# A change to a kernel

A Trainium2 kernel in raw Bass. Each change is traced through the code before it is run; then its result is given, and at the end why.

## The inputs

From the reference program:

~~~python
D_MODEL = 2048
BATCH = 1
SEQ = 256
DEPTH = 1
D_INNER_A = 3 * D_MODEL // 2
HEAD_DIM_A = 64
N_HEADS_A = D_INNER_A // HEAD_DIM_A
N_GROUPS_A = 8
HEADS_PER_GROUP = N_HEADS_A // N_GROUPS_A
D_STATE_A = 128
CONV_A = 4
CHUNK = 256
CONV_DIM_A = D_INNER_A + 2 * N_GROUPS_A * D_STATE_A
D_S5 = D_MODEL // 2
S5_GROUP = 16
N_GROUPS_S5 = D_S5 // S5_GROUP
S5_STATE = 64
D_FF = 256 * ((8 * D_MODEL // 3 + 255) // 256)
CONV_FFN = 3
EPS = 1e-6
DT_MIN = 1e-3
DT_MAX = 1e-1
EIG_MAX = -1e-4
IN_COLS = D_INNER_A + CONV_DIM_A + N_HEADS_A + D_S5 + 2 * D_MODEL
kernel_name = "hybrid_ssd_s5_gated_convffn"
~~~

The reference program's inputs, by name, type and shape:

~~~text
x: float32 [1, 256, 2048]
norm_mix_w: float32 [1, 2048]
w_in: float32 [1, 2048, 13360]
conv_a_w: float32 [1, 4, 5120]
conv_a_b: float32 [1, 5120]
dt_bias: float32 [1, 48]
a_log: float32 [1, 48]
d_a: float32 [1, 48]
norm_a_w: float32 [1, 3072]
w_proj_a: float32 [1, 3072, 2048]
s5_lam_re: float32 [1, 64, 64]
s5_lam_im: float32 [1, 64, 64]
s5_log_dt: float32 [1, 64]
s5_b_re: float32 [1, 64, 64, 16]
s5_b_im: float32 [1, 64, 64, 16]
s5_c_re: float32 [1, 64, 16, 64]
s5_c_im: float32 [1, 64, 16, 64]
s5_d: float32 [1, 1024]
w_s5_glu: float32 [1, 1024, 4096]
w_out: float32 [1, 2048, 2048]
norm_ffn_w: float32 [1, 2048]
w_up: float32 [1, 2048, 11264]
conv_ffn_w: float32 [1, 3, 11264]
conv_ffn_b: float32 [1, 11264]
w_down: float32 [1, 5632, 2048]
norm_final_w: float32 [2048]
~~~

## The kernel

This version passes the check below. Parts that the changes do not touch are left out, as marked.

~~~python
import math
from contextlib import ExitStack
import numpy as np
import concourse.bass as bass
from concourse import mybir
F32, F32R, I32 = mybir.dt.float32, mybir.dt.float32r, mybir.dt.int32
ALU, ACTF = mybir.AluOpType, mybir.ActivationFunctionType
ds = bass.ds
P = 128
L = 256
D_MODEL, D_INNER, D_S5, D_FF = 2048, 3072, 1024, 5632
HEADS, GROUPS = 48, 8
HPG = HEADS // GROUPS
# ... lines 14 to 20 left out
ML = L + P
# ... lines 22 to 37 left out
class Tally:
    def __init__(self, eng, sem):
        self.eng, self.sem, self.n, self.i, self.per, self.start = eng, sem, 0, None, 0, 0
    def enter(self, i, per, first=0):
        self.i, self.per, self.first, self.start = i, per, first, self.n
    def leave(self, turns):
        assert self.n - self.start == self.per, f"{self.n - self.start} steps in a turn, not {self.per}"
        self.i, self.n = None, self.start + (turns - self.first) * self.per
    def begun(self, ins):
        ins.then_inc(self.sem, 1)
        self.n += 1
    def hold(self, but=0):
        n = self.n - but
        self.eng.wait_ge(self.sem, n if self.i is None else self.i * self.per + (n - self.first * self.per))
    def done(self, ins):
        self.begun(ins)
        self.hold()
def build_program(nc, a, out):
    ctx = ExitStack()
    with ctx:
        base = nc.sbuf_base + -nc.sbuf_base % 64
        room = nc.sbuf_usable_end - base
        K = 1024
# ... lines 61 to 85 left out
        bz = at("bz", [P, 2, P], F32, 138 * K)
# ... lines 87 to 99 left out
        W = 176 * K
        dec = [at(f"dec{k}", [P, HALF, ML], F32, W + k * 4608) for k in range(2)]
        xst = at("xst", [P, TPG, L], F32, W + 9216)
        xtok = at("xtok", [P, 2, HPG * 64], F32, W + 12288)
        cbm = at("cbm", [P, ML], F32, W + 15360)
        mask = at("mask", [P, ML], F32, W + 16896)
        mask_in = at("mask_in", [P, ML], F32, W + 18432)
        ident = at("ident", [P, P], F32, W + 19968)
        dtt = at("dtt", [P, 2, HEADS], F32, W + 20480)
        dtx, dte, dtd = (at(n, [P, L], F32, k * K) for n, k in (("dtx", 126), ("dte", 127), ("dtd", 124)))
        dtw = at("dtw", [P, 3, L], F32, 152 * K)
# ... lines 111 to 113 left out
        C = W + 21 * K
# ... lines 115 to 120 left out
        rs = at("rs", [P, L], F32, C + 8832)
        sq = at("sq", [P, 2, L], F32, 185 * K)
        sqacc = at("sqacc", [P, 2, L], F32, 187 * K)
        ones = at("ones", [P, P], F32, C + 9856)
        s5k = at("s5k", [P, 2, S5T], F32, C + 10368)
        dtp = at("dtp", [P, 3], F32, C + 10624)
        scr = nc.dram_tensor("decay_rows", (HEADS, L), F32).ap()
        psum = ctx.enter_context(nc.psum_tensor("psum", [P, 8, 512], F32))
        BU = [psum[:, 6:8, 0:L], psum[:, 4:6, L:2 * L]]
        YS5 = psum[:, 5, 0:L]
# ... lines 131 to 137 stand in the diff
        parm_in, s5_in, h_in, out_done, scr_w = map(sem, ("parm_in", "s5_in", "h_in", "out_done", "scr_w"))
        dec_in = [sem("dec_in0"), sem("dec_in1")]
# ... lines 140 to 152 stand in the diff
            sem, ("ubs_ready", "ncz_ready", "bu_used", "modulus_ready", "ubx_in", "ubx0_in"))
        th_ready, sincos, bu_ready, ang_ready, tab_ready, x5_ready, y5_ready, cz_ready, y5_out, y5_gelu, y5_hi, y5_lo = map(
            sem, ("th_ready", "sincos", "bu_ready", "ang_ready", "tab_ready", "x5_ready", "y5_ready", "cz_ready",
                  "y5_out", "y5_gelu", "y5_hi", "y5_lo"))
        tap_ready = sem("tap_ready")
        z_done, conv_done, xbc_done, staged, cb_ready, xp_ready, scan_ready, exp_ready, m_ready, y_ready = map(
            sem, ("z_done", "conv_done", "xbc_done", "staged", "cb_ready", "xp_ready", "scan_ready", "exp_ready",
                  "m_ready", "y_ready"))
        ns_free = sem("ns_free")
        ysum_ready, yz_ready, ysq_ready, yns_ready, yrs_ready, yv_ready, yhi_ready, ylo_ready = map(
            sem, ("ysum_ready", "yz_ready", "ysq_ready", "yns_ready", "yrs_ready", "yv_ready", "yhi_ready", "ylo_ready"))
        ga_sig, gb_sig, glu_sig, m_sum, m_hi, m_lo, conv2_done, silu2_done, f_sum, f_hi, f_lo = map(
            sem, ("ga_sig", "gb_sig", "glu_sig", "m_sum", "m_hi", "m_lo", "conv2_done", "silu2_done", "f_sum",
# ... lines 166 to 169 left out
        def sums(g, half):
            b = 2 * (g % 2)
            return psum[:, b:b + 2, half * L:half * L + L]
        @block.sync
        def _(sp):
            for c in range(4):
                sp.dma_start(xin[:, 4 * c:4 * c + 4, :], a["x"][:, 4 * c:4 * c + 4, :]).then_inc(x_in[c], 16)
                if c == 0:
                    sp.dma_start(parm[:, 0:KT], a["parm"][:, 0:KT]).then_inc(parm_in, 16)
                sp.dma_start(raw[:, c, :], a["w_u"][c]).then_inc(w_in[c], 16)
                if c == 1:
                    sp.dma_start(s5in[:, :, :], a["s5_lam"]).then_inc(s5_in, 16)
            sp.dma_start(dtp[0:HEADS, 0:2], a["dtp"]).then_inc(dtp_in, 16)
            for name in list(PHASES)[1:]:
                groups, quads, per = PHASES[name]
                if name == "zx":
                    sp.dma_start(parm[:, KT:], a["parm"][:, KT:]).then_inc(parm_rest, 16)
                    sp.dma_start(craw[:, :, :, :], a["s5_c"]).then_inc(c_in, 16)
                    sp.wait_ge(u_ready, 1)
                    sp.wait_ge(vlo_ready, 1)
                    for to, frm in ((0, 64), (64, 0)):
                        sp.dma_start(ubx0[to:to + 64, :], ub[frm:frm + 64, 0, :]).then_inc(ubx0_in, 16)
                with sp.Fori(0, groups // per) as i:
                    for j in range(per * quads):
# ... lines 194 to 199 stand in the diff
            for c in range(4):
                sp.wait_ge(v_ready, 4 + c + 1)
                sp.dma_start(out[:, 4 * c:4 * c + 4, :], vn[:, 4 * c:4 * c + 4, :]).then_inc(out_done, 16)
            sp.wait_ge(out_done, 64)
        @block.gpsimd
        def _(pool):
# ... lines 206 to 212 stand in the diff
                        row = 32 * at_r + 16 * g
                        pool.dma_start(bz[row:row + 16, k, 64 * g:64 * g + 64],
                                       a["s5_b"][ds(blk * 8 + (2 * r + g), 1), :, k, :]
                                       .rearrange("o c n -> (o c) n")).then_inc(b_in[r], 16)
            def swap_u(blk):
                for to, frm in ((0, 64), (64, 0)):
                    pool.dma_start(ubx[to:to + 64, :], ub[frm:frm + 64, ds(blk, 1), :]
                                   .rearrange("p o n -> p (o n)")).then_inc(ubx_in, 16)
            def load_decay(g, half):
                rows = scr[ds(g * HPG + half * HALF, HALF), :]
                for lo, off in ((0, 0), (P, L)):
# ... lines 224 to 231 stand in the diff
            nc.gpsimd.iota(iotai[:, :], pattern=[[1, L]], base=0, channel_multiplier=0).then_inc(const_ready, 1)
            step.done(nc.gpsimd.memset(ident[:, :], 0.0))
            nc.gpsimd.affine_select(out=ident[:, :], in_=ident[:, :], compare_op=ALU.not_equal, fill=1.0, base=0,
                                    pattern=[[-1, P]], channel_multiplier=1).then_inc(const_ready, 1)
            for m, keep in ((mask, ALU.is_gt), (mask_in, ALU.is_ge)):
                step.done(nc.gpsimd.memset(m[:, :], 1.0))
                for off, width in ((0, L), (L, P)):
                    nc.gpsimd.affine_select(out=m[:, off:off + width], in_=m[:, off:off + width], compare_op=keep,
                                            fill=0.0, base=0, pattern=[[1, width]],
                                            channel_multiplier=-1).then_inc(const_ready, 1)
            def both(to, x, c, y, op0, op1):
                step.done(G.tensor_scalar(s5p[:, 20, :], x, c, None, op0))
                step.done(G.tensor_tensor(to, s5p[:, 20, :], y, op1))
            def horner(to, x, coefs):
                step.done(G.tensor_scalar(to, x, coefs[0], None, ALU.mult))
                for c in coefs[1:]:
                    both(to, to, c, x, ALU.add, ALU.mult)
            def mul(to, x, y, op=ALU.mult):
                step.done(G.tensor_tensor(to, x, y, op))
# ... lines 251 to 257 stand in the diff
            mul(s[15], lam_im, lam_im)
            G.tensor_tensor(s[14], s[14], s[15], ALU.add).then_inc(s5_square, 1)
            step.done(G.tensor_scalar(s[1], s5in[:, 2, :], -87.0, 88.0, ALU.max, ALU.min))
            step.done(G.tensor_scalar(s[2], s[1], LOG2E, MAGIC, ALU.mult, ALU.add))
            step.done(G.tensor_scalar(s[2], s[2], MAGIC, None, ALU.subtract))
            both(s[1], s[2], -LN2_HI, s[1], ALU.mult, ALU.add)
            both(s[1], s[2], -LN2_LO, s[1], ALU.mult, ALU.add)
            horner(s[3], s[1], [1.0 / math.factorial(k) for k in range(7, 0, -1)])
            step.done(G.tensor_scalar(s5i[:, :], s[2], 127.0, 8388608.0, ALU.add, ALU.mult))
            both(s[4], s[3], 1.0, s5i[:, :].bitcast(F32), ALU.add, ALU.mult)
            mul(s[6], lam_im, s[4])
            step.done(G.tensor_scalar(s[6], s[6], 1.0 / (2 * math.pi), None, ALU.mult))
            step.done(G.tensor_scalar(s[7], s[6], MAGIC, None, ALU.add))
            step.done(G.tensor_scalar(s[7], s[7], MAGIC, None, ALU.subtract))
            mul(s[6], s[6], s[7], ALU.subtract)
            G.tensor_scalar(angle, s[6], 0.5, -0.5, ALU.min, ALU.max).then_inc(th_ready, 1)
            mul(s[5], s[0], s[4])
            step.done(G.tensor_scalar(s[5], s[5], -88.0, 1.0 / 256, ALU.max, ALU.mult))
            horner(s[8], s[5], [1.0 / math.factorial(k) for k in range(6, 0, -1)])
            for _ in range(8):
                both(s[8], s[8], 2.0, s[8], ALU.add, ALU.mult)
            G.tensor_scalar(modulus, s[8], 1.0, None, ALU.add).then_inc(modulus_ready, 1)
            pool.wait_ge(modulus_ready, 1)
            pool.wait_ge(sincos, 2)
            both(s[11], s[10], 2.0, s[10], ALU.mult, ALU.mult)
# ... lines 283 to 304 stand in the diff
            mul(s[16], s[16], s[17], ALU.add)
            mul(s[16], s[16], s[15])
            mul(s[18], s[13], s[0])
            mul(s[19], s[12], lam_im)
            mul(s[18], s[18], s[19], ALU.subtract)
            mul(s[18], s[18], s[15])
            def wide(k):
                return s5p[:, k:k + 1, :].rearrange("p o j -> p j o").to_broadcast([P, S5T, 16])
            cr, ci, t0, t1 = craw[:, 0], craw[:, 1], ctmp[:, 0], ctmp[:, 1]
            pool.wait_ge(c_in, 16)
            mul(t0, cr, wide(16))
            mul(t1, ci, wide(18))
            mul(cfold[:, 0], t0, t1, ALU.subtract)
            mul(t0, cr, wide(18))
            mul(t1, ci, wide(16))
            step.done(G.tensor_scalar(t0, t0, -1.0, None, ALU.mult))
            G.tensor_tensor(cfold[:, 1], t0, t1, ALU.subtract).then_inc(s5p_ready, 1)
            def fill_c(blk):
                for g in range(2):
                    rows, at_g = slice(64 * g, 64 * g + 64), slice(16 * g, 16 * g + 16)
                    G.tensor_copy(cz[rows, :, :, at_g], cfold[rows, :, ds(blk * 4, 4), :]
                                  .rearrange("p c r n -> p r c n")).then_inc(cz_ready, 1)
                    pool.wait_ge(cz_ready, blk * 2 + (g + 1))
# ... lines 328 to 334 stand in the diff
                pool.wait_ge(bu_ready, i * 2 + 2)
                G.tensor_copy(ubs[:, :], ub[:, ds(i + 1, 1), :].rearrange("p o n -> p (o n)")).then_inc(ubs_ready, 1)
                swap_u(i + 1)
                load_b(i + 1, 2)
# ... lines 339 to 346 stand in the diff
            load_decay(0, 1)
            with pool.Fori(0, GROUPS - 1) as i:
                for half in range(2):
                    pool.wait_ge(y_ready, i * 2 + (half + 1))
                    load_decay(i + 1, half)
            pool.wait_ge(unit_used, UNIT0["out"])
            pool.dma_start(h[:, :, :], a["x"]).then_inc(h_in, 16)
            for n in range(2):
# ... lines 355 to 357 left out
                with pool.Fori(0, 8 - n) as i:
                    pool.wait_ge(sqacc_ready, i + (9 * n + 1))
                    pool.wait_ge(sq_ready, i + (8 * n + 1))
                    nc.gpsimd.tensor_tensor(sqacc[:, :, :], sqacc[:, :, :], sq[:, :, :],
                                            ALU.add).then_inc(sqacc_ready, 1)
        @block.scalar
        def _(act):
            step = Tally(act, act_step)
            fn = nc.scalar.activation
            def split_hi(n, ahead=0):
# ... lines 368 to 371 left out
                fn(whi[:, s, :], raw[:, s, :], ACTF.Copy).then_inc(hi_ready, 1)
            def take_hsum(g, end, gi=0, ui=0):
# ... lines 374 to 377 left out
                fn(hsum[:, tiles, :], sums(g, 1)[:, tiles, :], ACTF.Copy).then_inc(hsum_ready, 1)
            def root(count, to, nth):
                fn(rs[:, :], NS, ACTF.Ln, bias=EPS, scale=1.0 / count).then_inc(ns_free, 1)
                act.wait_ge(ns_free, nth)
                fn(rs[:, :], rs[:, :], ACTF.Exp, scale=-0.5).then_inc(to, 1)
            def phase(name):
                groups, quads, per = PHASES[name]
                return groups // per, per, quads, UNIT0[name], GROUP0[name]
            def squares(c):
                act.wait_ge(x_in[c], 16)
                fn(xsq[:, c], xin[:, 4 * c:4 * c + 4, :], ACTF.Square).then_inc(xsq_ready, 1)
            def weighed_hi(c):
                act.wait_ge(x_in[c], 16)
# ... lines 391 to 396 stand in the diff
                split_hi(c)
            for c in range(3):
                squares(c)
                split_hi(4 + c)
            squares(3)
            split_hi(7)
            take_hsum(0, 4)
            def group_hsum(name, i, r):
                _, per, quads, u0, g0 = phase(name)
                take_hsum(g0 + r, u0 + (r + 1) * quads, i * per, i * (per * quads))
            def normed_hi(c):
                act.wait_ge(v_ready, c + 1)
                fn(act16[:, 4 * c:4 * c + 4, 0:L], xin[:, 4 * c:4 * c + 4, :], ACTF.Copy).then_inc(vhi_ready, 1)
# ... lines 410 to 414 left out
            for r in range(1, 4):
                for j in range(4):
                    split_hi(UNIT0["u"] + r * 4 + j)
                    if r == 1 and j == 0:
                        act.wait_ge(dtp_in, 16)
                        fn(dtp[0:HEADS, 2:3], dtp[0:HEADS, 1:2], ACTF.Exp).then_inc(dt_exp, 1)
                        act.wait_ge(dt_in, 1)
                        fn(dte[0:HEADS, :], dte[0:HEADS, :], ACTF.Exp).then_inc(dt_exp, 1)
                    if r == 2 and j == 3:
                        act.wait_ge(th_ready, 1)
                        fn(s5p[:, 9, :], s5k[:, 0, :], ACTF.Sin, scale=TWO_PI).then_inc(sincos, 1)
                        fn(s5p[:, 10, :], s5k[:, 0, :], ACTF.Sin, scale=TWO_PI / 2).then_inc(sincos, 1)
# ... lines 427 to 432 left out
            act.wait_ge(parm_rest, 16)
            def angles(tile):
                f = s5k[:, 0, ds(tile, 1)]
                step.begun(fn(ang[:, 0, :], iota[:, :], ACTF.Identity, scale=f))
                step.done(fn(ang[:, 1, :], iota[:, :], ACTF.Identity, scale=f, bias=0.25))
                fn(angm[:, :, :], ang[:, :, :], ACTF.Identity, bias=MAGIC).then_inc(angm_ready, 1)
            def sines(k, count):
                act.wait_ge(ang_ready, count)
                fn(tab[k][:, :, :], ang[:, :, :], ACTF.Sin, scale=-TWO_PI).then_inc(tab_ready, 1)
            def group_tap(name, i, r):
# ... lines 443 to 447 left out
                for t in range(2):
# ... lines 449 to 452 left out
                    ins = fn(to.rearrange("p o n -> p (o n)"), cpad[:, t, 3:3 + L], ACTF.Identity,
                             scale=col("conv_a_w", q * 4 + 3), bias=col("conv_a_b", q))
                ins.then_inc(tap_ready, 1)
            def group_silu(name, i, r):
# ... lines 457 to 459 left out
                if name == "zx" and r % 2 == 0:
                    act.wait_ge(sum_ready, i * per + (g0 + r + 1))
                    to = zx[:, ds(i * 4 + r, 2), 0, :]
                    fn(to, to, ACTF.Silu).then_inc(z_done, 1)
                elif name == "zx":
# ... lines 465 to 467 left out
                    fn(to, to, ACTF.Silu).then_inc(xbc_done, 1)
                else:
                    act.wait_ge(conv_done, i * per + (12 + r + 1))
                    to = bc[:, ds(i * 4 + r, 1), :, :].rearrange("p o c n -> p (o c) n")
                    fn(to, to, ACTF.Silu).then_inc(xbc_done, 1)
            def minus_c(blk, start):
                if start:
                    act.wait_ge(s5p_ready, 1)
                else:
                    act.wait_ge(y5_ready, blk)
                for g in range(2):
                    rows = slice(64 * g, 64 * g + 64)
                    fn(ncz[rows, :, 16 * g:16 * g + 16], cfold[rows, 0, ds(blk * 4, 4), :], ACTF.Copy,
                       scale=-1.0).then_inc(ncz_ready, 1)
            def mixer_turn(name, i, blk, prev):
                _, per, quads, u0, g0 = phase(name)
                start = prev[0] == "u"
                for r in range(per):
# ... lines 486 to 491 left out
                    if r >= 2 or not start:
                        act.wait_ge(x5_ready, blk * 4 + (r - 1))
                    sines(r % 2, blk * 4 + (r + 1))
                    hi(1)
                    group_tap(*before)
                    if not last:
                        act.wait_ge(tab_ready, blk * 4 + (r + 1))
                        angles(blk * 4 + (r + 1))
                    if r == 2:
                        minus_c(blk, start)
# ... lines 502 to 504 left out
            act.wait_ge(u_ready, 1)
            fn(ubs[:, :], ub[:, 0, :], ACTF.Copy).then_inc(ubs_ready, 1)
# ... lines 507 to 510 left out
            with act.Fori(1, 6) as i:
# ... lines 512 to 519 left out
            def group_hi(g):
                act.wait_ge(yv_ready, g + 1)
                fn(y_hl[:, ds(g * TPG, TPG), 0:L], zx[:, ds(g * TPG, TPG), 1, :], ACTF.Copy).then_inc(yhi_ready, 1)
            def gate_turn(i, prev):
# ... lines 524 to 526 left out
                def decay(half):
                    act.wait_ge(scan_ready, i * 2 + (half + 1))
                    fn(dec[half][:, :, :], dec[half][:, :, :], ACTF.Exp).then_inc(exp_ready, 1)
                def stage():
                    fn(bst[:, :], bc[:, ds(i, 1), 0, :].rearrange("p o n -> p (o n)"), ACTF.Copy).then_inc(staged, 1)
                    fn(xst[:, :, :], zx[:, ds(i * TPG, TPG), 1, :], ACTF.Copy).then_inc(staged, 1)
                if prev is None:
# ... lines 534 to 558 left out
                if prev is not None:
# ... lines 560 to 564 left out
                fn(zx[:, ds(i * TPG, TPG), 0, :], zx[:, ds(i * TPG, TPG), 1, :], ACTF.Square).then_inc(ysq_ready, 1)
# ... lines 566 to 568 left out
            with act.Fori(1, GROUPS) as i:
                gate_turn(i, i - 1)
            def proj_turn(i):
                _, per, quads, u0, g0 = phase("proj")
                start = isinstance(i, int)
                for r in range(per):
                    for j in range(quads):
# ... lines 576 to 580 left out
                        if j == 3:
# ... lines 582 to 584 left out
                            fn(to, to, ACTF.Sigmoid).then_inc(ga_sig, 1)
                    if start and r == 1:
                        fn(ub[:, :, :], ub[:, :, :], ACTF.Gelu_apprx_tanh).then_inc(y5_gelu, 1)
                    take_hsum(g0 + r, u0 + (r + 1) * quads, i * per, i * (per * quads))
                    if start and r == 1:
                        act.wait_ge(y5_gelu, 1)
                        act.wait_ge(ylo_ready, 8)
                        fn(yb_hl[:, :, 0:L], ub[:, :, :], ACTF.Copy).then_inc(y5_hi, 1)
            proj_turn(0)
            with act.Fori(1, 4) as i:
                proj_turn(i)
            def glu_sigmoid(g):
                act.wait_ge(sum_ready, g + (GROUP0["glu"] + 1))
                fn(tsum[:, 1, :], tsum[:, 1, :], ACTF.Sigmoid).then_inc(glu_sig, 1)
            def merged_hi(g):
                act.wait_ge(m_sum, g + 1)
                fn(act16[:, ds(g, 1), 0:L], gates[:, ds(g, 1), :], ACTF.Copy).then_inc(m_hi, 1)
            def glu_turn(i, r, prev):
                _, per, quads, u0, g0 = phase("glu")
                to = gates[:, ds(i * 2 + (16 + r), 1), :]
                fn(to, to, ACTF.Sigmoid).then_inc(gb_sig, 1)
                split_hi(u0 + r * 2 + RING, i * 4)
                if prev is not None:
                    glu_sigmoid(prev)
                split_hi(u0 + r * 2 + 1 + RING, i * 4)
                if prev is not None:
# ... lines 611 to 614 left out
            with act.Fori(1, 8) as i:
# ... lines 616 to 619 left out
            def weighed_h_hi(g):
                act.wait_ge(hw_ready, g + 1)
                act.nop(nofuse=True)
                fn(nw[:, ds(g * 2, 2), 0:L], hw[:, :, :], ACTF.Copy).then_inc(hwhi_ready, 1)
            def residual_phase(name, n, i, r, prev=None, last=False):
                groups, quads, per = PHASES[name]
                u0, g0 = UNIT0[name], GROUP0[name]
                for j in range(quads):
                    if not (last and r == per - 1 and j >= quads - RING):
                        split_hi(u0 + r * quads + j + RING, i * (per * quads))
                    if prev is not None and j == 1:
# ... lines 631 to 634 left out
                fn(sq[:, :, :], h[:, ds(i * (2 * per) + 2 * r, 2), :], ACTF.Square).then_inc(sq_ready, 1)
            residual_phase("out", 0, 0, 0)
            residual_phase("out", 0, 0, 1, 0)
            with act.Fori(1, 4) as i:
# ... lines 639 to 641 left out
            def ff_silu(g):
                act.wait_ge(conv2_done, g + 1)
                fn(tsum[:, 0, :], tsum[:, 0, :], ACTF.Silu).then_inc(silu2_done, 1)
            def ff_hi(g, skip=0):
                act.wait_ge(f_sum, g + 1)
                fn(ff[:, ds(g + skip, 1), 0:L], tsum[:, 0:1, :], ACTF.Copy).then_inc(f_hi, 1)
            def up_turn(i, r, prev, skip=0):
                _, per, quads, u0, g0 = phase("up")
                for j in range(4):
                    split_hi(u0 + r * 4 + j + RING, i * 8)
                    if prev is not None and j == 0:
                        ff_silu(prev)
                    if prev is not None and j == 2:
                        ff_hi(prev, skip)
                    if prev is None and j == 2:
# ... lines 657 to 661 left out
            with act.Fori(1, 8) as i:
# ... lines 663 to 666 left out
            with act.Fori(9, 22) as i:
# ... lines 668 to 677 left out
        def _(dve):
# ... lines 679 to 684 left out
            def add_halves(to, g, gi=0):
                dve.wait_ge(hsum_ready, gi + (g + 1))
                tiles = slice(0, 1 if g == GROUP0["dt"] else 2)
                V.tensor_tensor(to, sums(g, 0)[:, tiles, :], hsum[:, tiles, :], ALU.add).then_inc(sum_ready, 1)
            def wide_rs(n):
                return rs[:, :].rearrange("p (o n) -> p o n", o=1).to_broadcast([P, n, L])
            def horner(to, x, coefs):
                step.done(V.tensor_scalar(to, x, coefs[0], None, ALU.mult))
                for c in coefs[1:]:
                    step.done(V.scalar_tensor_tensor(to, to, c, x, ALU.add, ALU.mult))
            def mul(to, x, y, op=ALU.mult):
                step.done(V.tensor_tensor(to, x, y, op))
            def weighed_lo(c):
                dve.wait_ge(xwhi_ready, c + 1)
                for k in range(4 * c, 4 * c + 4):
                    ins = V.scalar_tensor_tensor(nw[:, k, L:2 * L], xin[:, k, :], col("norm_mix", k), nw[:, k, 0:L],
# ... lines 701 to 709 left out
            mul(xsq[:, 1], xsq[:, 1], xsq[:, 2], ALU.add)
            split_lo(6)
            dve.wait_ge(xsq_ready, 4)
            V.tensor_tensor(xsq[:, 1], xsq[:, 1], xsq[:, 3], ALU.add).then_inc(xsq_sum, 1)
            split_lo(7)
            def dt_inputs():
                dve.wait_ge(sum_ready, GROUP0["dt"] + 1)
                dve.wait_ge(rs_ready, 1)
                mul(tsum[:, 0, :], tsum[:, 0, :], rs[:, :])
                dve.wait_ge(dtp_in, 16)
                x = dtx[0:HEADS, :]
                step.done(V.tensor_scalar(x, tsum[0:HEADS, 0, :], dtp[0:HEADS, 0:1], None, ALU.add))
                V.scalar_tensor_tensor(dte[0:HEADS, :], x, -1.0, x, ALU.mult, ALU.min).then_inc(dt_in, 1)
            def dt_inverse():
                dve.wait_ge(dt_exp, 2)
                dve.wait_ge(iota_ready, 1)
                step.done(V.tensor_scalar(dtd[0:HEADS, :], dte[0:HEADS, :], 2.0, None, ALU.add))
                V.reciprocal(dtd[0:HEADS, :], dtd[0:HEADS, :]).then_inc(dt_inv, 1)
            def normed(c):
                for k in range(4 * c, 4 * c + 4):
                    ins = V.scalar_tensor_tensor(xin[:, k, :], xin[:, k, :], col("norm_mix", k), rs[:, :],
                                                 ALU.mult, ALU.mult)
                ins.then_inc(v_ready, 1)
            def normed_lo(c):
                dve.wait_ge(vhi_ready, c + 1)
                k = slice(4 * c, 4 * c + 4)
                V.tensor_tensor(act16[:, k, L:2 * L], xin[:, k, :], act16[:, k, 0:L], ALU.subtract).then_inc(vlo_ready, 1)
# ... lines 737 to 740 left out
            def u_scaled(r):
                dve.wait_ge(sum_ready, u_group(r) + 1)
                to = ub[:, 2 * r:2 * r + 2, :]
                V.tensor_tensor(to, to, wide_rs(2), ALU.mult).then_inc(u_ready, 1)
# ... lines 745 to 776 left out
            lo(14)
            normed_lo(3)
            lo(15)
            def phase(name):
                groups, quads, per = PHASES[name]
                return groups // per, per, quads, UNIT0[name], GROUP0[name]
            sin2, cos2 = [[tab[b][:, k:k + 1, :].to_broadcast([P, 2, L]) for b in range(2)] for k in range(2)]
            def s5_fractions(count):
# ... lines 785 to 798 stand in the diff
                step.hold()
                V.tensor_tensor(sx[:, 0, :], rot1[:, 0, :], rot2[:, 1, :], ALU.add).then_inc(bu_used, 1)
                step.begun(V.tensor_tensor(sx[:, 1, :], rot1[:, 1, :], rot2[:, 0, :], ALU.subtract))
            def s5_scan(tile):
                step.hold()
                m = s5k[:, 1, ds(tile, 1)].to_broadcast([P, L])
                for k in range(2):
                    step.begun(V.tensor_tensor_scan(sx[:, k, :], m, sx[:, k, :], 0.0, ALU.mult, ALU.add))
# ... lines 807 to 810 left out
            def conv_pair(to, tile, taps, w, b, ready, tap_done=False):
                for k in range(taps - (2 if tap_done else 1), -1, -1):
                    off = 3 - (taps - 1) + k
                    for t in range(2):
                        src, q = cpad[:, t, off:off + L], tile + t
                        if k == taps - 1:
                            ins = V.tensor_scalar(to[t], src, col(w, q * taps + k), col(b, q), ALU.mult, ALU.add)
                        else:
                            if not (tap_done and k == taps - 2):
                                step.hold(but=1)
                            ins = V.scalar_tensor_tensor(to[t], src, col(w, q * taps + k), to[t], ALU.mult, ALU.add)
# ... lines 822 to 824 left out
            def s5_out(blk):
                dve.wait_ge(y5_ready, blk + 1)
                to = ub[:, ds(blk, 1), :].rearrange("p o n -> p (o n)")
                V.scalar_tensor_tensor(to, to, col("s5_d", blk), YS5, ALU.mult, ALU.add).then_inc(y5_out, 1)
# ... lines 829 to 857 left out
            def mixer_turn(name, i, blk, prev):
                _, per, quads, u0, g0 = phase(name)
                start = prev[0] == "u"
                for r in range(per):
                    def lo(j):
                        split_lo(u0 + r * quads + j + RING, i * (per * quads))
                    before = (name, i, r - 1) if r else prev
                    last = name == "bc" and i == 1 and r == per - 1
# ... lines 866 to 872 stand in the diff
                    if r == 1 and start:
                        dve.wait_ge(scr_w, 16)
                    s5_scan(tile)
                    lo(2)
                    cpad_free(*before)
                    if r == 0 and not start:
                        s5_out(blk - 1)
                    s5_turn_on(r)
                    if not last:
                        s5_fractions(blk * 4 + (r + 2))
                    lo(3)
            s5_fractions(1)
            dve.wait_ge(modulus_ready, 1)
            dve.wait_ge(parm_rest, 16)
            mixer_turn("zx", 0, 0, ("u", 0, 2))
            with dve.Fori(1, 6) as i:
# ... lines 889 to 893 left out
            def group_norm(g):
                dve.wait_ge(yrs_ready, g + 1)
                for k in range(TPG):
                    x = zx[:, ds(g * TPG + k, 1), 1, :].rearrange("p o n -> p (o n)")
                    ins = V.scalar_tensor_tensor(x, x, col("norm_a", g * TPG + k), rs[:, :], ALU.mult, ALU.mult)
# ... lines 899 to 904 left out
            def gate_turn(i, prev):
# ... lines 906 to 908 left out
                def scan(half):
                    dve.wait_ge(dec_in[half], i * 32 + 32)
                    for k in range(HALF):
                        ins = V.tensor_tensor_scan(dec[half][:, k, :], dec[half][:, k, :], mask[:, :], 0.0,
                                                   ALU.add, ALU.mult)
                    ins.then_inc(scan_ready, 1)
                def blocks(half):
                    dve.wait_ge(exp_ready, i * 2 + (half + 1))
                    V.tensor_tensor(dec[half][:, :, :], dec[half][:, :, :],
                                    cbm[:, :].rearrange("p (o n) -> p o n", o=1).to_broadcast([P, HALF, ML]),
                                    ALU.mult).then_inc(m_ready, 1)
                def tokens():
# ... lines 921 to 926 stand in the diff
                            XP[k].rearrange("p (h n) -> p h n", h=HPG),
                            dtt[:, k, ds(i * HPG, HPG)].rearrange("p (h o) -> p h o", o=1).to_broadcast([P, HPG, 64]),
                            ALU.mult)
                    step.done(ins)
                if prev is None:
                    lo(0)
                    group_sums("bc", 1, 3)
                    scan(0)
# ... lines 935 to 959 left out
                if prev is None:
# ... lines 961 to 963 left out
                for k in range(TPG):
                    x = zx[:, ds(i * TPG + k, 1), 1, :].rearrange("p o n -> p (o n)")
                    ins = V.scalar_tensor_tensor(x, x, col("d_a", i * TPG + k), YY[k], ALU.mult, ALU.add)
                step.done(ins)
# ... lines 968 to 972 left out
                mul(t[0], t[0], t[1], ALU.add)
                V.tensor_tensor(t[0], t[0], t[2], ALU.add).then_inc(ysum_ready, 1)
# ... lines 975 to 977 left out
            with dve.Fori(1, GROUPS) as i:
# ... lines 979 to 981 left out
            def proj_turn(i):
                _, per, quads, u0, g0 = phase("proj")
                start = isinstance(i, int)
                for r in range(per):
# ... lines 986 to 995 left out
                    mul(to, tsum[:, :, :], to)
# ... lines 997 to 999 left out
            with dve.Fori(1, 4) as i:
# ... lines 1001 to 1003 left out
            def merge(g):
                gb, ga = gates[:, ds(g + 16, 1), :], gates[:, ds(g, 1), :]
                dve.wait_ge(glu_sig, g + 1)
                mul(tsum[:, 0, :], tsum[:, 0, :], tsum[:, 1, :])
                mul(tsum[:, 0:1, :], tsum[:, 0:1, :], gb)
                V.tensor_tensor(ga, ga, tsum[:, 0:1, :], ALU.add).then_inc(m_sum, 1)
# ... lines 1010 to 1013 left out
            def glu_turn(i, r, prev):
                _, per, quads, u0, g0 = phase("glu")
                split_lo(u0 + r * 2 + RING, i * 4)
                if prev is not None:
                    merge(prev)
                split_lo(u0 + r * 2 + 1 + RING, i * 4)
                if prev is not None:
# ... lines 1021 to 1024 left out
            with dve.Fori(1, 8) as i:
# ... lines 1026 to 1047 left out
            def residual_phase(name, i, r, prev=None, last=False):
                groups, quads, per = PHASES[name]
                u0, g0 = UNIT0[name], GROUP0[name]
                for j in range(quads):
                    if not (last and r == per - 1 and j >= quads - RING):
                        split_lo(u0 + r * quads + j + RING, i * (per * quads))
                    if prev is not None and j == 0:
# ... lines 1055 to 1058 left out
                    if prev is not None and j == 2 and name == "out":
# ... lines 1060 to 1063 left out
                mul(hg, hg, hsum[:, :, :], ALU.add)
                V.tensor_tensor(hg, sums(g0 + r, 0), hg, ALU.add).then_inc(sum_ready, 1)
            residual_phase("out", 0, 0)
            residual_phase("out", 0, 1, 0)
            with dve.Fori(1, 4) as i:
# ... lines 1069 to 1082 left out
            def up_turn(i, r, prev, skip=0):
                _, per, quads, u0, g0 = phase("up")
                for j in range(4):
                    split_lo(u0 + r * 4 + j + RING, i * 8)
                    if prev is not None and j == 1:
                        ff_product(prev)
                    if prev is not None and j == 3:
# ... lines 1090 to 1093 left out
                mul(cpad[:, :, 3:3 + L], cpad[:, :, 3:3 + L], wide_rs(2))
# ... lines 1095 to 1097 left out
            with dve.Fori(1, 8) as i:
# ... lines 1099 to 1104 left out
            with dve.Fori(9, 22) as i:
# ... lines 1106 to 1121 left out
        def _(pe):
            mm = nc.tensor.matmul
            def unit(name, r, q, act, i=0):
# ... lines 1125 to 1130 left out
                for k in range(4):
                    row = 4 * q + k
                    x = act[:, row + (KT if name == "down" and row >= KT else 0), :]
                    first, last = q == 0 and k == 0, q == quads - 1 and k == 3
# ... lines 1135 to 1137 left out
                    for t in tiles:
                        mm(psum[:, b + t, :], whi[:, s, cols(t)], x, start=first, stop=False)
                    for t in tiles:
                        ins = mm(psum[:, b + t, L:2 * L], wlo[:, s, cols(t)], x[:, 0:L], start=False, stop=last)
                ins.then_inc(unit_used, 1)
            def ones_sum(parts):
                for k, x in enumerate(parts):
                    ins = mm(NS, ones[:, :], x, start=k == 0, stop=k == len(parts) - 1)
                return ins
            pe.wait_ge(const_ready, 1)
            for k in range(24):
                mm(WARM, ones[:, :], ones[:, :], start=True, stop=True)
# ... lines 1150 to 1152 left out
            for q in range(4):
                unit("dt", 0, q, nw)
            pe.wait_ge(xsq_ready, 1)
            for k in range(4):
                mm(NS, ones[:, :], xsq[:, 0, k, :], start=k == 0, stop=False)
            pe.wait_ge(xsq_sum, 1)
            for k in range(4):
                ins = mm(NS, ones[:, :], xsq[:, 1, k, :], start=False, stop=k == 3)
            ins.then_inc(ns_ready, 1)
# ... lines 1162 to 1181 stand in the diff
                    pe.wait_ge(ubx_in, blk * 32)
                for k, u in enumerate((ubs, ubx0 if first else ubx)):
                    for j in (r, r + 1):
                        rows = slice(32 * (j ^ 2 * k), 32 * (j ^ 2 * k) + 32)
                        ins = mm(BU[j % 2][:, k, :], bz[rows, k, :], u[rows, :], start=True, stop=True)
                ins.then_inc(bu_ready, 1)
            def s5_products(blk):
                pe.wait_ge(cz_ready, blk * 2 + 2)
                pe.wait_ge(ncz_ready, blk * 2 + 2)
                pe.wait_ge(x5_ready, blk * 4 + 4)
# ... lines 1192 to 1196 left out
            def mixer_turn(name, i, blk, prev):
                for r in range(4):
                    for q in range(4):
                        if prev is None and r == 0:
                            pe.wait_ge(vlo_ready, q + 1)
                        unit(name, r, q, act16, i)
                        if q == 0 and r % 2 == 0:
                            s5_drive(blk, r, prev is None)
                        if q == 1 and r == 0 and prev is not None:
                            s5_products(prev)
            mixer_turn("zx", 0, 0, None)
            with pe.Fori(1, 6) as i:
                mixer_turn("zx", i, i, i - 1)
            with pe.Fori(0, 2) as i:
# ... lines 1211 to 1214 left out
            def gate_turn(i, prev):
                def heads(half):
                    pe.wait_ge(m_ready, i * 2 + (half + 1))
                    for k in range(HALF):
                        hd = half * HALF + k
                        y = YY[hd // 2][64 * (hd % 2):64 * (hd % 2) + 64]
                        x = slice(64 * hd, 64 * hd + 64)
                        mm(y, xtok[:, 0, x], dec[half][:, k, 0:L], start=True, stop=False)
                        ins = mm(y[:, P:L], xtok[:, 1, x], dec[half][:, k, L:ML], start=False, stop=True)
                    ins.then_inc(y_ready, 1)
                unit("gate", 0, 0, act16, i)
                if prev is not None:
                    unit("gate", 0, 1, act16, i)
                    group_squares(prev)
                else:
                    unit("gate", 0, 1, act16, i)
                    unit("gate", 0, 2, act16, i)
                    s5_products(7)
                    unit("gate", 0, 3, act16, i)
                    pe.wait_ge(y5_out, 8)
                pe.wait_ge(staged, i * 2 + 2)
# ... lines 1236 to 1241 stand in the diff
                ins.then_inc(xp_ready, 1)
                if prev is not None:
                    unit("gate", 0, 2, act16, i)
                    unit("gate", 0, 3, act16, i)
                unit("gate", 1, 0, act16, i)
                if prev is None:
                    for q in range(1, 4):
                        unit("gate", 1, q, act16, i)
# ... lines 1250 to 1253 left out
                if prev is not None:
# ... lines 1255 to 1257 left out
            with pe.Fori(1, GROUPS) as i:
                gate_turn(i, i - 1)
            def plain_turn(name, i, src, ready=None, need=None):
                groups, quads, per = PHASES[name]
                for r in range(per):
                    for q in range(quads):
                        if ready is not None and r == 0:
                            pe.wait_ge(ready, need(q))
                        unit(name, r, q, src, i)
                        if name == "proj" and ready is not None and r == 0 and q == 0:
                            group_squares(GROUPS - 1)
                        if name == "up" and ready is not None and r == 0 and q == 2:
                            pe.wait_ge(sqacc_ready, 9)
                            ones_sum([sqacc[:, k, :] for k in range(2)]).then_inc(ns_ready, 1)
            for name, src, ready, need in (("proj", y_hl, ylo_ready, lambda q: (4 * q + 3) // TPG + 1),
# ... lines 1273 to 1278 left out
                with pe.Fori(1, groups // per) as i:
                    plain_turn(name, i, src)
            pe.wait_ge(sqacc_ready, 17)
            for k in range(4):
                if k == 2:
                    pe.wait_ge(sq_ready, 16)
                ins = mm(NS, ones[:, :], (sqacc if k < 2 else sq)[:, k % 2, :], start=k == 0, stop=k == 3)
# ... lines 1286 to 1299 left out
def kernel(**inputs):
# ... lines 1301 to 1304 left out
    cut = np.cumsum([0, D_INNER, D_INNER, 1024, 1024, HEADS, D_S5, 2 * D_MODEL])
# ... lines 1306 to 1313 left out
    a = {
# ... lines 1315 to 1319 left out
        "dtp": np.ascontiguousarray(np.stack([v["dt_bias"][0], v["a_log"][0]], axis=1)),
# ... lines 1321 to 1325 left out
        "s5_b": np.ascontiguousarray(np.stack([v["s5_b_re"][0], v["s5_b_im"][0]]).transpose(1, 3, 0, 2)),
# ... lines 1327 to 1339 left out
~~~

## The check

Each version is built for the chip and then run in the instruction-level simulator with its race detector on. The run must end, and the outputs must be finite and agree with the reference within bounds. A version can fail by a data race, a semaphore race, a deadlock, NaN or inf, wrong values, a read of memory that it has not written, or a refusal by the build. The simulator fills memory that was never written with NaN and refuses most reads of bytes that still belong to an earlier tile.

## Change 1, to the kernel above

~~~diff
--- before.py
+++ after.py
@@ -131,7 +131,7 @@
         CB, XP = psum[:, 4, 0:ML], [psum[:, 5, 0:ML], psum[:, 6, 0:ML]]
         YY = [psum[:, 7, 0:L], psum[:, 7, L:2 * L], psum[:, 4, 0:L]]
         NS, WARM = psum[:, 7, 0:L], psum[:, 6, 0:P]
-        DTT = psum[:, 5, 0:2 * HEADS].rearrange("p (s h) -> p s h", s=2)
+        DTT = psum[:, 5, ML:ML + 2 * HEADS].rearrange("p (s h) -> p s h", s=2)
         def sem(name):
             return ctx.enter_context(nc.semaphore(name))
         x_in, w_in, b_in = [[sem(f"{n}{k}") for k in range(4)] for n in ("x_in", "w_in", "b_in")]
@@ -140,13 +140,13 @@
         hi_ready, lo_ready, unit_used, hsum_ready, sum_ready = map(
             sem, ("hi_ready", "lo_ready", "unit_used", "hsum_ready", "sum_ready"))
         dve_step, act_step, pool_step, const_ready = map(sem, ("dve_step", "act_step", "pool_step", "const_ready"))
-        c_in, parm_rest = sem("c_in"), sem("parm_rest")
+        c_in, parm_rest, b0_in = sem("c_in"), sem("parm_rest"), sem("b0_in")
         xsq_sum, xwhi_ready, xwlo_ready, hw_ready, hwhi_ready, hwlo_ready = map(
             sem, ("xsq_sum", "xwhi_ready", "xwlo_ready", "hw_ready", "hwhi_ready", "hwlo_ready"))
         xsq_ready, sq_ready, sqacc_ready, ns_ready, rs_ready, v_ready, vhi_ready, vlo_ready = map(
             sem, ("xsq_ready", "sq_ready", "sqacc_ready", "ns_ready", "rs_ready", "v_ready", "vhi_ready", "vlo_ready"))
-        dtp_in, dt_in, dt_exp, dt_row, dt_T, dt_v, dt_inv = map(
-            sem, ("dtp_in", "dt_in", "dt_exp", "dt_row", "dt_T", "dt_v", "dt_inv"))
+        dtp_in, dt_in, dt_exp, dt_row, dt_inv = map(
+            sem, ("dtp_in", "dt_in", "dt_exp", "dt_row", "dt_inv"))
         s5_square, s5_inv, s5p_ready, u_ready, iota_ready, angm_ready = map(
             sem, ("s5_square", "s5_inv", "s5p_ready", "u_ready", "iota_ready", "angm_ready"))
         ubs_ready, ncz_ready, bu_used, modulus_ready, ubx_in, ubx0_in = map(
@@ -194,6 +194,14 @@
                         n = UNIT0[name] + j
                         sp.wait_ge(lo_ready, i * (per * quads) + (n - RING + 1))
                         first = 4 if name == "u" else 0
+                        if name == "u" and j < 8:
+                            if j == 0:
+                                sp.wait_ge(const_ready, 2)
+                            r, g = j // 2, j % 2
+                            for k, at_r in ((0, r), (1, r ^ 2)):
+                                row = 32 * at_r + 16 * g
+                                sp.dma_start(bz[row:row + 16, k, 64 * g:64 * g + 64],
+                                             a["s5_b"][2 * r + g, :, k, :]).then_inc(b0_in, 16)
                         sp.dma_start(raw[:, n % RING, :],
                                      a["w_" + name][ds(i * (per * quads) + (first + j), 1), :, :]
                                      .rearrange("o p n -> (o p) n")).then_inc(w_in[n % RING], 16)
@@ -206,7 +214,7 @@
             step = Tally(pool, pool_step)
             G = nc.gpsimd
             nc.gpsimd.memset(ones[:, :], 1.0).then_inc(const_ready, 1)
-            step.done(nc.gpsimd.memset(bz[:, :, :], 0.0))
+            nc.gpsimd.memset(bz[:, :, :], 0.0).then_inc(const_ready, 1)
             def load_b(blk, r):
                 for k, at_r in ((0, r), (1, r ^ 2)):
                     for g in range(2):
@@ -224,8 +232,6 @@
                     pool.dma_start(dec[half][:, :, off:off + L - lo],
                                    rows[:, lo:L].rearrange("(o h) n -> o h n", o=1).to_broadcast([P, HALF, L - lo])
                                    ).then_inc(dec_in[half], 16)
-            for r in range(4):
-                load_b(0, r)
             nc.gpsimd.memset(cz[:, :, :, :], 0.0).then_inc(const_ready, 1)
             nc.gpsimd.memset(ncz[:, :, :], 0.0).then_inc(const_ready, 1)
             nc.gpsimd.memset(cpad[:, :, :], 0.0).then_inc(const_ready, 1)
@@ -251,7 +257,7 @@
             s = [s5p[:, k, :] for k in range(20)]
             lam_im, angle, modulus = s5in[:, 1, :], s5k[:, 0, :], s5k[:, 1, :]
             pool.wait_ge(s5_in, 16)
-            pool.wait_ge(const_ready, 10)
+            pool.wait_ge(const_ready, 11)
             G.tensor_copy(iota[:, :], iotai[:, :]).then_inc(iota_ready, 1)
             step.done(G.tensor_scalar(s[0], s5in[:, 0, :], EIG_MAX, None, ALU.min))
             mul(s[14], s[0], s[0])
@@ -283,22 +289,6 @@
             mul(s[12], modulus, s[11])
             mul(s[12], s[8], s[12], ALU.subtract)
             mul(s[13], modulus, s[9])
-            ratio, square, series = (dtw[0:HEADS, k, :] for k in range(3))
-            pool.wait_ge(dt_inv, 1)
-            pool.wait_ge(vlo_ready, 1)
-            mul(ratio, dtd[0:HEADS, :], dte[0:HEADS, :])
-            mul(square, ratio, ratio)
-            step.done(G.tensor_scalar(series, square, 1.0 / 13, None, ALU.mult))
-            for k in (11, 9, 7, 5, 3):
-                step.done(G.tensor_scalar(series, series, 1.0 / k, None, ALU.add))
-                mul(series, series, square)
-            step.done(G.tensor_scalar(series, series, 1.0, 2.0, ALU.add, ALU.mult))
-            mul(series, series, ratio)
-            step.done(G.tensor_scalar(square, dtx[0:HEADS, :], 0.0, None, ALU.max))
-            mul(series, series, square, ALU.add)
-            G.tensor_scalar(ratio, series, dtp[0:HEADS, 2:3], -1.0, ALU.mult, ALU.mult).then_inc(dt_row, 1)
-            pool.wait_ge(dt_row, 1)
-            pool.dma_start(scr[:, :], ratio).then_inc(scr_w, 16)
             pool.wait_ge(s5_inv, 1)
             mul(s[16], s[12], s[0])
             mul(s[17], s[13], lam_im)
@@ -328,7 +318,7 @@
             pool.wait_ge(s5p_ready, 1)
             fill_c(0)
             pool.wait_ge(u_ready, 4)
-            with pool.Fori(0, 7) as i:
+            def next_block(i):
                 pool.wait_ge(bu_ready, i * 2 + 1)
                 load_b(i + 1, 0)
                 load_b(i + 1, 1)
@@ -339,8 +329,28 @@
                 load_b(i + 1, 3)
                 pool.wait_ge(y5_ready, i + 1)
                 fill_c(i + 1)
+            next_block(0)
+            dt = rs[0:HEADS, :]
+            ratio, square, series = (dtw[0:HEADS, k, :] for k in range(3))
+            pool.wait_ge(dt_inv, 1)
+            pool.wait_ge(vlo_ready, 1)
+            pool.wait_ge(u_ready, 4)
+            mul(ratio, dtd[0:HEADS, :], dte[0:HEADS, :])
+            mul(square, ratio, ratio)
+            step.done(G.tensor_scalar(series, square, 1.0 / 13, None, ALU.mult))
+            for k in (11, 9, 7, 5, 3):
+                step.done(G.tensor_scalar(series, series, 1.0 / k, None, ALU.add))
+                mul(series, series, square)
+            step.done(G.tensor_scalar(series, series, 1.0, 2.0, ALU.add, ALU.mult))
+            mul(series, series, ratio)
+            step.done(G.tensor_scalar(square, dtx[0:HEADS, :], 0.0, None, ALU.max))
+            mul(dt, series, square, ALU.add)
+            G.tensor_scalar(ratio, dt, dtp[0:HEADS, 2:3], -1.0, ALU.mult, ALU.mult).then_inc(dt_row, 1)
+            pool.wait_ge(dt_row, 1)
+            pool.dma_start(scr[:, :], ratio).then_inc(scr_w, 16)
+            with pool.Fori(1, 7) as i:
+                next_block(i)
             pool.wait_ge(scr_w, 16)
-            pool.wait_ge(dt_v, 1)
             pool.wait_ge(bu_ready, 16)
             load_decay(0, 0)
             pool.wait_ge(y5_ready, 8)
@@ -391,6 +401,8 @@
                 for k in range(4 * c, 4 * c + 4):
                     ins = fn(nw[:, k, 0:L], xin[:, k, :], ACTF.Identity, scale=col("norm_mix", k))
                 ins.then_inc(xwhi_ready, 1)
+            act.wait_ge(const_ready, 1)
+            fn(rs[:, 0:1], ones[:, 0:1], ACTF.Copy)
             act.wait_ge(parm_in, 16)
             for c in range(4):
                 weighed_hi(c)
@@ -785,14 +797,11 @@
                 dve.wait_ge(angm_ready, count)
                 V.scalar_tensor_tensor(ang[:, :, :], angm[:, :, :], MAGIC, ang[:, :, :], ALU.subtract,
                                        ALU.subtract).then_inc(ang_ready, 1)
-            def s5_turn_back(r, count, half, first, dt):
+            def s5_turn_back(r, count, half, first):
                 if not first:
                     dve.wait_ge(x5_ready, count - 1)
                 dve.wait_ge(tab_ready, count)
                 dve.wait_ge(bu_ready, half)
-                if dt:
-                    dve.wait_ge(dt_T, 1)
-                    V.tensor_copy(dtt[:, :, :], DTT).then_inc(dt_v, 1)
                 V.tensor_tensor(rot1[:, :, :], BU[r % 2], cos2[r % 2], ALU.mult)
                 step.begun(V.tensor_tensor(rot2[:, :, :], BU[r % 2], sin2[r % 2], ALU.mult))
             def s5_inputs():
@@ -866,7 +875,7 @@
                     tile = blk * 4 + r
                     lo(0)
                     group_sums(*before)
-                    s5_turn_back(r, blk * 4 + (r + 1), blk * 2 + (r // 2 + 1), start and r == 0, start and r == 2)
+                    s5_turn_back(r, blk * 4 + (r + 1), blk * 2 + (r // 2 + 1), start and r == 0)
                     s5_inputs()
                     lo(1)
                     group_conv(*before)
@@ -921,6 +930,8 @@
                     dve.wait_ge(cb_ready, i + 1)
                     V.tensor_tensor(cbm[:, :], CB, mask_in[:, :], ALU.mult)
                     dve.wait_ge(xp_ready, i + 1)
+                    if prev is None:
+                        step.done(V.tensor_copy(dtt[:, :, :], DTT))
                     for k in range(2):
                         ins = V.tensor_tensor(
                             xtok[:, k, :].rearrange("p (h n) -> p h n", h=HPG),
@@ -1162,20 +1173,16 @@
             for r in range(3):
                 for q in range(4):
                     unit("u", r, q, nw)
-            pe.wait_ge(const_ready, 10)
+            pe.wait_ge(const_ready, 11)
             pe.wait_ge(u_ready, 1)
             def s5_drive(blk, r, first=False):
                 pe.wait_ge(ubs_ready, blk + 1)
                 if not (first and r == 0):
                     pe.wait_ge(bu_used, blk * 4 + r)
-                if first and r == 2:
-                    pe.wait_ge(dt_row, 1)
-                    for k in range(2):
-                        ins = nc.tensor.transpose(DTT[:, k, :], dtw[0:HEADS, 2, k * P:k * P + P],
-                                                  ident[0:HEADS, 0:HEADS])
-                    ins.then_inc(dt_T, 1)
-                for j in (r, r + 1):
-                    pe.wait_ge(b_in[j], blk * 64 + 64)
+                if first:
+                    pe.wait_ge(b0_in, 256)
+                for j in () if first else (r, r + 1):
+                    pe.wait_ge(b_in[j], blk * 64)
                 if first:
                     pe.wait_ge(ubx0_in, 32)
                 else:
@@ -1236,6 +1243,10 @@
                 c = bc[:, ds(i, 1), 1, :].rearrange("p o n -> p (o n)")
                 mm(CB[:, 0:L], bst[:, 0:P], c, start=True, stop=True)
                 mm(CB[:, L:ML], bst[:, P:L], c[:, P:L], start=True, stop=True).then_inc(cb_ready, 1)
+                if prev is None:
+                    pe.wait_ge(dt_row, 1)
+                    for k in range(2):
+                        nc.tensor.transpose(DTT[:, k, :], rs[0:HEADS, k * P:k * P + P], ident[0:HEADS, 0:HEADS])
                 for k in range(2):
                     for t in range(TPG):
                         ins = nc.tensor.transpose(XP[k][:, t * P:t * P + P], xst[:, t, k * P:k * P + P], ident[:, :])
~~~

### Trace

1. The diff, hunk by hunk.
- DTT moves to bank 5, columns 384:480 (`ML = 384`, 96 columns).
- Semaphore `b0_in` is added; `dt_T` and `dt_v` go.
- SP issues the block-0 `bz` loads in phase "u", for j 0 to 7, after `const_ready` 2.
- The `bz` memset now increments `const_ready`, and the four `load_b(0, r)` calls go. The pool wait rises from 10 to 11.
- The pool's dt series moves from before `s5_inv` to after a peeled `next_block(0)`. Its result goes to `rs[0:HEADS, :]`, and the `Fori` now runs 1 to 7.
- ACT gains an early Copy into `rs[:, 0:1]`.
- DVE loses the dtt copy in `s5_turn_back`; `tokens` gains it for the first gate turn.
- PE waits for `const_ready` 11, for `b0_in` 256 on the first block, and for `b_in` at `blk * 64`. Its DTT transposes move to gate turn 0 and read `rs`.

2. Does the `const_ready` total match? The increments are ones 1, bz 2, cz 3, ncz 4, cpad 5, iota 6, ident 7, and four affine selects 8 to 11. The waits at 11 are met. SP's wait at 2 follows the bz memset, as all increments come from the one Pool stream. Dropping one `step.done` changes the later holds consistently, since `Tally` counts while building.

3. Does `b0_in` reach 256? j 0 to 7 gives r 0 to 3 and g 0 to 1, with two DMAs each. That makes 16 DMAs of 16, so 256 if phase "u" makes one trip. PE runs `for r in range(3)` with four quads, and the mixer's previous group is `("u", 0, 2)`, which fits 12 units in one trip; the PHASES table itself is left out. The source `a["s5_b"][2 * r + g, :, k, :]` is [16, 64] after the transpose to (64, 16, 2, 64), equal to the destination. Only the full count is waited for, so sharing the semaphore among DMAs is harmless.

4. Do later `bz` loads count correctly? `load_b(1, r)` makes four DMAs, so `b_in[r]` is 64, and PE at blk 1 waits for 64. At blk 7 it waits for 448, seven loads of 64. The pool overwrites block 0's rows only after `bu_ready` 1, and PE has passed `b0_in` 256 by then. This agrees.

5. Is the early ACT Copy into `rs` ordered with later users? It reads `ones` after `const_ready` 1. The later `xsq_ready` increments come from the same ACT queue, which the Trainium skill calls strict FIFO. PE waits for them before `ns_ready`, on which the norm depends. The bytes C+8832 to C+9856 end where `ones` begins. Nothing is lost there.

6. Does the pool overwrite `rs` while DVE still needs it? The new write comes after `u_ready` 4 and after `next_block(0)`, which includes `pool.wait_ge(y5_ready, i + 1)`. PE passes `vlo_ready` 4 in mixer turn 0 before any `s5_products`, so every `normed` read would be finished. The overwrite is ordered, but only through `y5_ready`. That makes it necessary to ask whether the pool can pass that wait.

7. The pool's order is now `next_block(0)`, then the dt series, then `pool.dma_start(scr[:, :], ratio).then_inc(scr_w, 16)`. This is the only printed increment of `scr_w`. Who waits for it? There is the pool itself before `load_decay(0, 0)`, and there is DVE in `mixer_turn`:
`if r == 1 and start:` / `dve.wait_ge(scr_w, 16)`, immediately before `s5_scan(tile)`. The hunk in that function changes only the `s5_turn_back` call, so these two lines survive.

8. Run DVE's turn 0 (blk 0, `prev = ("u", 0, 2)`, start true). At r = 0 it runs `s5_turn_back`, `s5_inputs` (`bu_used` 1), the scan and `s5_turn_on(0)`. At r = 1 it runs `s5_turn_back`, `s5_inputs` (`bu_used` 2) and `group_conv`, and then stops until `scr_w` is 16. `s5_turn_on(1)`, and r = 2 and 3, stand behind it on the same queue.

9. Run the pool's `next_block(0)`. `bu_ready` 1 comes from `s5_drive(0, 0)`. `bu_ready` 2 comes from `s5_drive(0, 2)`, which needs `bu_used` 2; this was given at DVE r = 1 before the blocked wait, so it can arrive, and the ubs copy and loads run. Then the pool waits for `y5_ready` 1.

10. Who gives `y5_ready` 1? The increment itself is in lines left out, but the name and its use before `s5_out`, which reads YS5, place it in PE's `s5_products(blk)`. The first such call is `s5_products(0)`, in turn 1 at r = 0, q = 1. It opens with `pe.wait_ge(x5_ready, blk * 4 + 4)`, so `x5_ready` must be 4. The counts elsewhere agree on one `x5_ready` per r: ACT waits for `blk * 4 + (r - 1)`, and DVE's `s5_turn_back` waits for `count - 1`, which at r = 1 is 1.

11. Can `x5_ready` reach 4 with DVE held at r = 1? The value for tile 1 depends on `s5_scan(1)`, which stands after the held wait. Tiles 2 and 3 need DVE's turn-back and scan too. Therefore `x5_ready` stays at 1. The circle is: DVE waits for `scr_w` 16; the pool issues that DMA only after `y5_ready` 1; PE signals that only after `x5_ready` 4; DVE supplies the inputs for that only after its wait.

12. Did the removed order avoid this? Before the change, the series and the `scr` DMA ran before `s5p_ready` and `fill_c(0)`, needing only `dt_inv` and `vlo_ready` 1. Both come from DVE before the mixer. The moved block brings its release behind the peeled block, while the wait that goes with it stays.

13. The remaining places. DTT at columns 384:480 misses XP[0] at 0:384, and its transposes come after `y5_out` 8, so the old BU and YS5 readers of bank 5 are finished. DVE copies DTT after `xp_ready`, which PE increments after both DTT transposes. The transposes wait for `dt_row`, incremented after `rs` was written and held. `tokens` fills `dtt` before its first use. All of this lies past the block.

14. Weighing: the cycle needs no particular schedule and is met in the first mixer turn. The new SBUF accesses met before it are ordered. The forecast is a hang, with DVE held at `dve.wait_ge(scr_w, 16)` and the pool at `y5_ready` 1. The one reserve is that the `x5_ready` and `y5_ready` increments stand in unprinted lines.

Verdict before the run: it deadlocks (chance of passing: 3 in 100).

### Result

The version deadlocked.

~~~text
DeadlockException: Deadlock detected!
simulate(): machine quiescent with 43 timeline(s) still parked — deadlock:
  core 0 I-11195: parked on SemWait { wait: SyncWait { sync_type: semaphore, id: 120, ant_name: Some("lo_ready"), wait_mode: sem_ge_reg, wait_value: None, wait_reg: Some("SP_tmp_347") }, receive_overhead_ns: 0 }
  core 0 I-1645: parked on SemWait { wait: SyncWait { sync_type: semaphore, id: 168, ant_name: Some("y5_ready"), wait_mode: sem_ge_imm, wait_value: Some(1), wait_reg: None }, receive_overhead_ns: 35 }
  core 0 I-2118: parked on SemWait { wait: SyncWait { sync_type: semaphore, id: 165, ant_name: Some("ang_ready"), wait_mode: sem_ge_imm, wait_value: Some(3), wait_reg: None }, receive_overhead_ns: 8 }
  core 0 I-4112: parked on SemWait { wait: SyncWait { sync_type: semaphore, id: 116, ant_name: Some("scr_w"), wait_mode: sem_ge_imm, wait_value: Some(16), wait_reg: None }, receive_overhead_ns: 11 }
  core 0 I-7108: parked on SemWait { wait: SyncWait { sync_type: semaphore, id: 120, ant_name: Some("lo_ready"), wait_mode: sem_ge_imm, wait_value: Some(31), wait_reg: None }, receive_overhead_ns: 29 }
[cut]
~~~

## Trying a fix

Steps 7 to 11 found it: I-4112 is DVE at `scr_w` 16, I-1645 the pool at `y5_ready` 1; the message is cut. A repair must issue `scr` before `next_block(0)`. The place before `s5_inv` keeps buffer order; `u_ready` 4 and `vlo_ready` 4 must free `rs`.

~~~diff
--- before.py
+++ after.py
@@ -290,4 +290,22 @@
             mul(s[12], s[8], s[12], ALU.subtract)
             mul(s[13], modulus, s[9])
+            dt = rs[0:HEADS, :]
+            ratio, square, series = (dtw[0:HEADS, k, :] for k in range(3))
+            pool.wait_ge(dt_inv, 1)
+            pool.wait_ge(vlo_ready, 4)
+            pool.wait_ge(u_ready, 4)
+            mul(ratio, dtd[0:HEADS, :], dte[0:HEADS, :])
+            mul(square, ratio, ratio)
+            step.done(G.tensor_scalar(series, square, 1.0 / 13, None, ALU.mult))
+            for k in (11, 9, 7, 5, 3):
+                step.done(G.tensor_scalar(series, series, 1.0 / k, None, ALU.add))
+                mul(series, series, square)
+            step.done(G.tensor_scalar(series, series, 1.0, 2.0, ALU.add, ALU.mult))
+            mul(series, series, ratio)
+            step.done(G.tensor_scalar(square, dtx[0:HEADS, :], 0.0, None, ALU.max))
+            mul(dt, series, square, ALU.add)
+            G.tensor_scalar(ratio, dt, dtp[0:HEADS, 2:3], -1.0, ALU.mult, ALU.mult).then_inc(dt_row, 1)
+            pool.wait_ge(dt_row, 1)
+            pool.dma_start(scr[:, :], ratio).then_inc(scr_w, 16)
             pool.wait_ge(s5_inv, 1)
             mul(s[16], s[12], s[0])
@@ -330,24 +348,5 @@
                 pool.wait_ge(y5_ready, i + 1)
                 fill_c(i + 1)
-            next_block(0)
-            dt = rs[0:HEADS, :]
-            ratio, square, series = (dtw[0:HEADS, k, :] for k in range(3))
-            pool.wait_ge(dt_inv, 1)
-            pool.wait_ge(vlo_ready, 1)
-            pool.wait_ge(u_ready, 4)
-            mul(ratio, dtd[0:HEADS, :], dte[0:HEADS, :])
-            mul(square, ratio, ratio)
-            step.done(G.tensor_scalar(series, square, 1.0 / 13, None, ALU.mult))
-            for k in (11, 9, 7, 5, 3):
-                step.done(G.tensor_scalar(series, series, 1.0 / k, None, ALU.add))
-                mul(series, series, square)
-            step.done(G.tensor_scalar(series, series, 1.0, 2.0, ALU.add, ALU.mult))
-            mul(series, series, ratio)
-            step.done(G.tensor_scalar(square, dtx[0:HEADS, :], 0.0, None, ALU.max))
-            mul(dt, series, square, ALU.add)
-            G.tensor_scalar(ratio, dt, dtp[0:HEADS, 2:3], -1.0, ALU.mult, ALU.mult).then_inc(dt_row, 1)
-            pool.wait_ge(dt_row, 1)
-            pool.dma_start(scr[:, :], ratio).then_inc(scr_w, 16)
-            with pool.Fori(1, 7) as i:
+            with pool.Fori(0, 7) as i:
                 next_block(i)
             pool.wait_ge(scr_w, 16)
~~~

The failed run had the pool past `u_ready` 4 while DVE stood at `scr_w`, so that count needs no `scr` write. With `scr` issued before the first block, DVE can go on to `x5_ready` 4. The new risk is that `u_ready` 4 now stands before `s5p_ready`: an unprinted dependence of the last u group on the folded tables would close another circle. The later DTT path in the gate phase is also untested. Chance of passing: 77 in 100.

The patched version passed the check.

The pass confirms that the circle is gone; the patched version was not run on a chip. The patch cures the fault but gives up moving the series behind the C folding and the first block. "A repair must issue `scr` before `next_block(0)`" is false: a place inside `next_block(0)`, ahead of its `y5_ready` wait, also breaks the circle. Dropping DVE's `dve.wait_ge(scr_w, 16)` breaks it too, but what that wait guards rests on left-out lines. "Keeps buffer order" guesses at left-out lines. No run tested `vlo_ready` 4 alone.

## Why change 1 failed

The rule comes from the code: each engine's stream meets its waits in order, so an increment moved behind a wait must not be needed, directly or through other engines, before that wait can be fed. In the kernel before the change, the `scr` DMA stood before `fill_c(0)`, with no wait for `y5_ready` ahead of it. A chip would hang too (not run), because semaphore waits work the same way there.

The trace in hindsight. The forecast was right, by the real cause. Steps 7 to 11 decided it. Recounted: `const_ready` 11, `b0_in` 16 × 16 = 256, `b_in` 64 and 448, and XP[0] ending at column 384 all hold. At least three details are false, and none changes the forecast. Step 6 says that the overwrite of `rs` is ordered only through `y5_ready`, but the wait for `bu_ready` 2 in `next_block(0)` orders it already: `s5_drive(0, 2)` follows PE's wait for `vlo_ready` 4. Step 10 says that `s5_products` opens with the `x5_ready` wait, but the waits for `cz_ready` and `ncz_ready` stand before it. Step 12 says that the old block needed only `dt_inv` and `vlo_ready` 1, but it also stood behind the pool's earlier waits, such as `sincos` 2; none of the printed ones is for `y5_ready`. Steps 10 and 11 rested on left-out lines for the `y5_ready` and `x5_ready` increments, as the trace said, and the result agrees with them. The message also shows a wait for `lo_ready` 31 parked, likely PE's: PE then stood ahead of `s5_products(0)`, waiting for a DVE split behind the held wait, so the circle closed before the `x5_ready` wait was reached. The result also confirms step 9's claim that `bu_ready` 2 arrives. Step 3 leaned on the unprinted PHASES table. Step 13's accesses lie beyond the hang, so the failing run does not test them; the patched version reached them and passed.

To carry over. When a semaphore increment is moved behind other waits, list every remaining wait on that semaphore, and follow the waits now ahead of the increment back to see whether what feeds them stands behind one of the listed waits.
